# A change to a kernel

A Trainium2 kernel in Tile. Each change is traced through the code before it is run; then its result is given, and at the end why.

## The inputs

From the reference program:

~~~python
D_MODEL = 1024
BATCH = 1
SEQ = 512
DEPTH = 2
GRID_W = 64
CTX_LEN = 256
HEAD_DIM = 64
A_HEADS = 6
A_KV = 2
B_HEADS = 4
B_QK_DIM = HEAD_DIM // 2
C_HEADS = 6
C_KV = 2
MIX_WIDTH = (A_HEADS + B_HEADS + C_HEADS) * HEAD_DIM
IN_WIDTHS = (A_HEADS * HEAD_DIM, A_KV * HEAD_DIM, A_KV * HEAD_DIM,
             B_HEADS * HEAD_DIM, B_HEADS * HEAD_DIM, B_HEADS * HEAD_DIM,
             C_HEADS * HEAD_DIM, C_KV * HEAD_DIM, C_KV * HEAD_DIM)
IN_WIDTH = sum(IN_WIDTHS)
D_FF = -(-(8 * D_MODEL) // (3 * 256)) * 256
WINDOW = 128
Q_BLOCK = 128
ROPE_THETA = 10000.0
EPS = 1e-6
NEG_INF = -1e30
kernel_name = 'hybrid_parallel_heads_dit_block'
_drawn_inputs = setup_inputs
def setup_inputs(seed: int = 0) -> dict:
    key = jax.random.key(seed)
    ks = jax.random.split(key, 24)
    D = D_MODEL
    def nrm(k, shape, scale):
        return jax.random.normal(k, shape, jnp.float32) * scale
    return {
        'x': nrm(ks[0], (BATCH, SEQ, D), 1.0),
        'c': nrm(ks[1], (BATCH, D), 1.0),
        'ctx': nrm(ks[2], (BATCH, CTX_LEN, D), 1.0),
        'c_ctx': nrm(ks[3], (D,), 1.0),
        'w_ada': nrm(ks[4], (DEPTH, D, 6 * D), 0.5 * D ** -0.5),
        'b_ada': nrm(ks[5], (DEPTH, 6 * D), 0.02),
        'g_attn': 1.0 + nrm(ks[6], (DEPTH, D), 0.05),
        'g_ffn': 1.0 + nrm(ks[7], (DEPTH, D), 0.05),
        'w_in': nrm(ks[8], (DEPTH, D, IN_WIDTH), D ** -0.5),
        'g_q': 1.0 + nrm(ks[9], (DEPTH, HEAD_DIM), 0.05),
        'g_k': 1.0 + nrm(ks[10], (DEPTH, HEAD_DIM), 0.05),
        'lam_q1': nrm(ks[11], (DEPTH, B_QK_DIM), 0.1),
        'lam_k1': nrm(ks[12], (DEPTH, B_QK_DIM), 0.1),
        'lam_q2': nrm(ks[13], (DEPTH, B_QK_DIM), 0.1),
        'lam_k2': nrm(ks[14], (DEPTH, B_QK_DIM), 0.1),
        'g_subln': 1.0 + nrm(ks[15], (DEPTH, HEAD_DIM), 0.05),
        'sink_logit': nrm(ks[16], (DEPTH, C_HEADS), 0.5),
        'w_out': nrm(ks[17], (DEPTH, MIX_WIDTH, D), MIX_WIDTH ** -0.5),
        'w_ff1': nrm(ks[18], (DEPTH, D, D_FF), D ** -0.5),
        'w_ff3': nrm(ks[19], (DEPTH, D, D_FF), D ** -0.5),
        'w_ff2': nrm(ks[20], (DEPTH, D_FF, D), D_FF ** -0.5),
        'g_final': 1.0 + nrm(ks[21], (D,), 0.05),
    }
def setup_inputs(seed=0):
    import zlib
    import numpy as np
    out = dict(_drawn_inputs(seed))
    spreads = {}
    factors = {'g_attn': 7.139,
     'g_q': 8.0,
     'g_k': 8.0,
     'lam_q1': 5.791,
     'lam_k1': 8.0,
     'lam_q2': 8.0,
     'lam_k2': 8.0,
     'g_subln': 6.975,
     'sink_logit': 8.0}
    for name, (base, spread) in spreads.items():
        noise = np.random.default_rng([zlib.crc32(name.encode()), seed]).standard_normal(out[name].shape)
        drawn = base * np.exp(spread * noise) if base else spread * noise
        out[name] = jnp.asarray(drawn.astype(out[name].dtype))
    for name, factor in factors.items():
        out[name] = (out[name] * factor).astype(out[name].dtype)
    return out
~~~

## The kernel

This version passes the check below. Parts that the changes do not touch are left out, as marked.

~~~python
import heapq
import math
from contextlib import ExitStack, contextmanager
from itertools import product
import numpy as np
import concourse.bass as bass
import concourse.tile as tile
from concourse import mybir
from concourse._compat import with_exitstack
F32 = mybir.dt.float32
F32R = mybir.dt.float32r
AF = mybir.ActivationFunctionType
ALU = mybir.AluOpType
AX = mybir.AxisListType
PSUM = bass.MemoryType.PSUM
DRAM = bass.MemoryType.DRAM
D = 1024
KT = 8
SEQ = 512
CTX = 256
NX = 4
NC = 2
FF_CUT = (0, 2, 3, 4, 6)
LEAD = {"proj": 205, "ada": 60, "out": 74, "ff": 39, "else": 100}
ORDER = ["ddd P0 dd P1 dBdd P2 BeABeeAeBededBAABABAeeBeeeeeeeCAAACCCCCAC",
         "P1 P0 B P2 ABBBCAACAABCCCAAB"]
FF_TAIL = (4, 4)
WINO = (0, 1)
HOMES = ({'pt': 8, 's': 4}, {'pt': 6, 's': 4})
FF_ADA = "dddd"
PV_RUN = {"A": 2, "B": 2, "C": 2}
QK_AHEAD = 238
ADA_AHEAD = 300
SM_AHEAD = 39
DFF = 2816
FT = DFF // 128
EPS = 1e-6
MASKED = -1e30
COLS = {("a", "q"): (0, 384), ("a", "k"): (384, 128),
        ("b", "q0"): (640, 128), ("b", "q1"): (768, 128), ("b", "k"): (896, 256),
        ("c", "q"): (1408, 384), ("c", "k"): (1792, 128)}
SWITCH = 0.095
MODE_AHEAD = 30
SA = 0.125
SB = 32.0 ** -0.5
SLOTS = {"u": 39, "pt": 8, "s": 7, "y": 24, "rb": 2, "S": 2, "T": 4, "ropeG": 1}
class _Op:
    __slots__ = ("pos", "alts", "deps", "tiles", "dma", "gate", "tag", "boost",
                 "users", "left", "banks", "ready", "end", "eng", "calls", "at", "cost", "name", "mode", "port")
class _Queue:
    def __init__(self, plan, eng):
        self.plan, self.eng = plan, eng.split("|")
    def __getattr__(self, method):
        def record(*args, **kw):
            self.plan.any([(e, "tensor_copy" if method == "copy" and e != "act" else method, args, kw)
                           for e in self.eng])
        return record
class Plan:
    AFTER = {"pe": 0.2, "act": 0.14, "dve": 0.13, "pool": 0.07, "sp": 0.9}
    def __init__(self, nc, given):
        self.real = {"pe": nc.tensor, "act": nc.scalar, "dve": nc.vector, "pool": nc.gpsimd, "sp": nc.sync}
        self.given = {a.tensor.name for a in given}
        self.ops, self.acc, self.tile_tag = [], {}, {}
        self.first, self.last, self.alloc, self.by_rows = {}, {}, {}, set()
        self.label, self.lead, self.group = "", LEAD["else"], None
    def queue(self, eng):
        return _Queue(self, eng)
    def tile(self, pool, shape, dt, tag, name):
        t = pool.tile(shape, dt, tag=tag, name=name)
        self.tile_tag[t.tensor.name] = tag
        return t
    @contextmanager
    def together(self):
        self.group = []
        yield
        ops, self.group = self.group, None
        self.add([(o[0], None, o) for o in ops])
    @staticmethod
    def is_ap(a):
        return hasattr(a, "ap") and hasattr(a, "tensor")
    def region(self, ap):
        shape, dims = ap.tensor.shape, list(ap.ap)
        if ap.space == DRAM:
            g = max(1, int(np.prod(shape)) // 256)
            a = ap.offset // g
            b = (ap.offset + sum(s * (n - 1) for s, n in dims)) // g
            return ((1 << (b - a + 1)) - 1) << a
        row = int(np.prod(shape[1:]))
        g = max(1, row // 64)
        p0, f0 = divmod(ap.offset, row)
        p1 = p0 + dims[0][1]
        free = sorted((tuple(d) for d in dims[1:]), reverse=True)
        inner = 1
        while free and free[-1][0] <= inner:
# ... lines 95 to 105 left out
    def banks(self, ap):
        g = max(1, int(np.prod(ap.tensor.shape[1:])) // 64)
        w, m = 512 // g, self.region(ap)
        masks = [((1 << w) - 1) << (b + 130 * q) for q in range(4) for b in range(0, 64, w)]
        return [bank for bank in masks if m & bank]
# ... lines 111 to 135 left out
    def shares_port(self, eng, method, args, kw):
        if eng == "pool":
            return method != "dma_start"
        if eng != "dve" or method == "memset":
            return False
        ins = [a for a in args[1:] if self.is_ap(a) and a.space != PSUM and int(np.prod(a.shape[1:])) > 1]
        if method.startswith("tensor_scalar") or method == "tensor_copy":
            return bool(ins) and args[0].space != PSUM
        return len(ins) > 1
    def any(self, alts):
        if self.group is not None:
            self.group.append(alts[0])
        else:
            self.add([(a[0], a, None) for a in alts])
    def add(self, alts):
# ... lines 151 to 158 left out
        op.mode = calls[0][2][0].shape[0] if calls[0][0] == "pe" else 0
# ... lines 160 to 163 left out
        deps, tiles, banks = set(), set(), set()
        for eng, _, args, kw in calls:
# ... lines 166 to 173 left out
            todo = []
            if eng == "pe" and kw.get("start", True):
                ws, _ = self.acc.setdefault(args[0].tensor.name, ([], []))
                m = sum(self.banks(args[0]))
                deps.update(o for o, mm in ws if mm & m and o < op.pos and self.ops[o].alts[0][0] == "pe")
            for aps, wr in ((reads, False), (writes, True)):
                for ap in aps:
                    name = ap.tensor.name
# ... lines 182 to 188 left out
                    if wr:
                        deps.update(o for o, mm in rs if mm & m)
                    todo.append((name, m, wr))
            for name, m, wr in todo:
                ws, rs = self.acc[name]
# ... lines 194 to 196 left out
                else:
                    rs.append((op.pos, m))
                if name in self.tile_tag:
                    tiles.add(name)
        deps.discard(op.pos)
        op.deps, op.tiles, op.banks = deps, tiles, banks
        for t in tiles:
            self.first.setdefault(t, op.pos)
            self.last[t] = op.pos
        self.ops.append(op)
    def schedule(self):
        ops, n = self.ops, len(self.ops)
        to_go = {}
        for op in ops:
            op.users, op.left, op.ready = [], len(op.deps), 0.0
            for d in op.deps:
                ops[d].users.append(op)
            for t in op.tiles:
                to_go[t] = to_go.get(t, 0) + 1
        level = {tag: np.zeros(n + 1, np.int32) for tag in SLOTS}
        for t, a in self.first.items():
            level[self.tile_tag[t]][a:self.last[t] + 1] += 1
        for tag, lv in level.items():
            if lv.max() > SLOTS[tag]:
                raise ValueError(f"{tag}: {lv.max()} tiles alive of {SLOTS[tag]} at {ops[int(lv.argmax())].tag}")
        slots = {tag: [0.0] * b for tag, b in SLOTS.items()}
        t_end = dict.fromkeys(to_go, 0.0)
        free_at = dict.fromkeys(self.real, 0.0)
        cand = {e: [] for e in self.real}
        dma_free, now, frontier = 0.0, 0.0, 0
        mode, port = 128, 0.0
        done, order = [False] * n, []
        bank_end = {}
        def after_others(op, e):
            return max((end for b in op.banks for e2, end in bank_end.get(b, {}).items() if e2 != e), default=0.0)
        def offer(op):
            for k, (e, c, _) in enumerate(op.alts):
                heapq.heappush(cand[e], (op.pos - op.boost, op.pos, k, c))
# ... lines 235 to 237 left out
        while len(order) < n:
            best = None
            for e in sorted(free_at, key=free_at.get):
# ... lines 241 to 244 left out
                while heap and len(seen) < 250:
                    item = heapq.heappop(heap)
                    op = ops[item[1]]
                    if done[item[1]]:
                        continue
                    seen.append(item)
                    if e == "pe" and soon is not None and item[0] > soon[1][0] + MODE_AHEAD and soon[0] <= t0 + SWITCH + 1e-9:
                        break
# ... lines 253 to 262 left out
                    for t in op.tiles:
                        if t not in self.alloc:
                            need.setdefault(self.tile_tag[t], []).append(t)
                    fits = True
                    for tag, ts in need.items():
                        k = len(ts)
# ... lines 269 to 272 left out
                        at = max(at, sorted(slots[tag])[k - 1])
                        if b > frontier and level[tag][frontier:b].max() + k > SLOTS[tag]:
                            full[tag] = b
                            fits = False
# ... lines 277 to 288 left out
            op = ops[pos]
            done[pos] = True
            op.eng, op.calls, op.at, op.cost = e, op.alts[k][2], now, c
            for t in op.tiles:
# ... lines 293 to 303 left out
                op.end = now + c + self.AFTER[e]
            if e == "pe":
                mode = op.mode
            if op.port[e]:
                port = now + c
            for b in op.banks:
                bank_end.setdefault(b, {})[e] = op.end
            order.append(op)
            for t in op.tiles:
                t_end[t] = max(t_end[t], op.end)
                to_go[t] -= 1
                if not to_go[t]:
                    tag = self.tile_tag[t]
                    slots[tag].append(t_end[t])
                    level[tag][self.alloc[t]:self.last[t] + 1] -= 1
            while frontier < n and done[frontier]:
                frontier += 1
            for u in op.users:
                u.left -= 1
                ue = u.alts[0][0]
                u.ready = max(u.ready, now + c if e == ue == "pe" else op.end + (0.08 if ue == "pe" else 0.0))
                if not u.left:
                    offer(u)
        return order
    def issue(self, tc):
        order = self.schedule()
        with tc.manual_schedule():
            for op in order:
                for e, method, args, kw in op.calls:
                    getattr(self.real[op.eng], method)(*args, **kw)
@with_exitstack
def dit_block(
    ctx: ExitStack,
    tc: tile.TileContext,
    x, c, ctx_in, c_ctx, w_ada, b_ada, g_attn, g_ffn, w_in, g_q, g_k,
    lam_q1, lam_k1, lam_q2, lam_k2, g_subln, sink_logit, w_out, w_ff1, w_ff3, w_ff2, g_final,
    k_ident, k_mask, k_ones, k_ropeA, k_ropeB,
    out,
):
    nc = tc.nc
    plan = Plan(nc, (
        x, c, ctx_in, c_ctx, w_ada, b_ada, g_attn, g_ffn, w_in, g_q, g_k, lam_q1, lam_k1, lam_q2, lam_k2,
        g_subln, sink_logit, w_out, w_ff1, w_ff3, w_ff2, g_final, k_ident, k_mask, k_ones, k_ropeA, k_ropeB, out))
    act, dve, pe, pool, sp = (plan.queue(e) for e in ("act", "dve", "pe", "pool", "sp"))
    act_dve, dve_pool = plan.queue("act|dve"), plan.queue("dve|pool")
    pools = {tag: ctx.enter_context(tc.tile_pool(name="p" + tag, bufs=SLOTS[tag])) for tag in ("u", "pt", "s", "y", "rb")}
    cp = ctx.enter_context(tc.tile_pool(name="cp", bufs=1))
    pools["S"] = ctx.enter_context(tc.tile_pool(name="pS", bufs=SLOTS["S"], space=PSUM))
    pools["T"] = ctx.enter_context(tc.tile_pool(name="pT", bufs=SLOTS["T"], space=PSUM))
    dr = ctx.enter_context(tc.tile_pool(name="dr", bufs=1, space=DRAM))
    cnt = [0]
    def nm(s):
        cnt[0] += 1
        return f"{s}{cnt[0]}_"
    def new(tag, shape, name, dt=F32):
        return plan.tile(pools[tag], [128] + list(shape), dt, tag, nm(name))
    def U(shape, dt=F32, name="u"):
        return new("u", shape, name, dt)
    def S2(shape, name="s", dt=F32):
        return new("s", shape, name, dt)
    def tiny(n):
        return new("y", [n], "t")
    def PT():
        return new("T", [512], "T")
    def PS():
        return new("S", [1024], "S")
    def C(shape, name, dt=F32):
        return cp.tile([128] + list(shape), dt, tag=name, name=name)
    def f(ap):
        return ap.bitcast(F32)
    def sub(eng, o, a, b):
        eng.tensor_tensor(o, a, b, ALU.subtract)
    plan.label = "const"
    prow = C([128], "prow")
    plan.by_rows.add(prow.tensor.name)
    sp.dma_start(prow[0:8], c.rearrange("b (k p) -> (b k) p", p=128))
    sp.dma_start(prow[8:16], c_ctx.rearrange("(k p) -> k p", p=128))
    ident = C([128], "ident")
    sp.dma_start(ident, k_ident)
    sp.dma_start(prow[16:32], g_attn.rearrange("l (k p) -> (l k) p", p=128))
    x_rows = []
    for i in range(2):
        x_rows.append(U([1024], name="x"))
        sp.dma_start(x_rows[i], x[0, 128 * i:128 * i + 128, :])
    brow = C([512], "brow")
    sp.dma_start(brow[0:24], b_ada.rearrange("l (j n) -> (l j) n", n=512))
    pcol = C([50], "pcol")
    def to_pcol(r0, r1):
        t = PT()
        pe.transpose(t[:, 0:r1 - r0], prow[r0:r1, :], ident[r0:r1, r0:r1])
        dve.tensor_copy(pcol[:, r0:r1], t[:, 0:r1 - r0])
    to_pcol(0, 32)
# ... lines 396 to 405 left out
    gscr = dr.tile([2, 2, 2, 1024], F32, tag="gscr", name="gscr")
    def ada_first(a, ps):
        for kt in range(KT):
            w = U([2, 256], name="wa")
            sp.dma_start(w, w_ada[0, kt * 128:kt * 128 + 128, 0:2048].rearrange("p (v n) -> p v n", v=2)[:, :, 256 * a:256 * a + 256])
            with plan.together():
                for g in range(4):
                    pe.matmul(ps[32 * g:32 * g + 32, 0:128], lhsT=cstat[:, kt, :],
                              rhs=w[:, g // 2, 128 * (g % 2):128 * (g % 2) + 128], start=(kt == 0), stop=False)
        R = ada_bias(ps[:, 0:128], [(2 * (g // 2) + a // 2, 256 * (a % 2) + 128 * (g % 2)) for g in range(4)])
        q = vector_cols(R, ps[:, 256:512])
        norm_coefs([t[:, 2 * a:2 * a + 2] for t in mods[0, 0]], q[:, 0:2], q[:, 2:4], pcol[:, 16 + 2 * a:18 + 2 * a])
    def ada_bias(ps, parts):
        n = ps.shape[1]
        with plan.together():
            for g, (j, c0) in enumerate(parts):
                pe.matmul(ps[32 * g:32 * g + 32, :], lhsT=ident[0:24, j:j + 1].to_broadcast([24, 32]),
                          rhs=brow[0:24, c0:c0 + n], start=False, stop=True)
        R = S2([n], "R")
        act_dve.copy(R, ps)
        return R
    def new_coefs(tag):
        return tuple(C([8, 2], n + tag) for n in ("sc", "sh"))
    def norm_coefs(coef, qs, qc, gcol):
        sc, sh = coef
        dve.scalar_tensor_tensor(sc, qc, 1.0, gcol.rearrange("p (k o) -> p k o", o=1).to_broadcast(list(qc.shape)),
                                 op0=ALU.add, op1=ALU.mult)
        dve.tensor_copy(sh, qs)
    ada_eng = ["d"]
    def ada_vector(l, v, rs):
        accs, out = {}, []
        def add(lhsT, src):
            if not out:
                out.append(PT()[:, 0:256])
                first = True
            else:
                first = False
            with plan.together():
                for g in range(4):
                    pe.matmul(out[0][32 * g:32 * g + 32, :], lhsT=lhsT, rhs=src[:, 256 * g:256 * g + 256],
                              start=first, stop=False)
        for kt in range(KT):
# ... lines 448 to 451 left out
            else:
                for r in rs:
# ... lines 454 to 459 left out
                    else:
# ... lines 461 to 463 left out
                        else:
                            pool.tensor_tensor(tmp, w, col.to_broadcast([128, 1024]), ALU.mult)
                        pool.tensor_tensor(accs[r], accs[r], tmp, ALU.add)
            yield
# ... lines 468 to 470 left out
    def vector_cols(R, t):
        m = R.shape[1] // 128
        with plan.together():
            for j in range(m):
                pe.transpose(t[:, 128 * j:128 * j + 128], R[:, 128 * j:128 * j + 128], ident)
        q = C([4 * m, 2], nm("cols"))
        dve.tensor_copy(q.rearrange("p (g j) r -> p g j r", j=m),
                        t[:, 0:128 * m].rearrange("p (j g r) -> p g j r", j=m, r=32)[:, :, :, 0:2])
        return q
    def gate_write(l, w, R):
        for g in range(4):
            sp.dma_start(gscr[l, w, :, 256 * g:256 * g + 256], R[32 * g:32 * g + 2, :])
    def gate_read(l, w, r):
        gts = []
        for hf in range(2):
            gt = new("pt", [512], "gate")
            sp.dma_start(gt, gscr[l, w, r:r + 1, 512 * hf:512 * hf + 512].to_broadcast([128, 512]))
            gts.append(gt)
        return gts
    mods = {}
    def ada_run(l, vs, rs):
        q = {}
        for v in vs:
            R = yield from ada_vector(l, v, rs)
            if v in (2, 5):
                gate_write(l, v // 3, R)
            else:
                q[v] = vector_cols(R, PT())
            if v in (1, 4):
                mods[l, v // 3] = new_coefs(f"{v}_{l}")
                norm_coefs(mods[l, v // 3], q[v - 1], q[v], pcol[:, (16, 32)[v // 3] + 8 * l:(24, 40)[v // 3] + 8 * l])
    def ada_later():
        yield from ada_run(0, (5,), (0, 1))
        yield from ada_run(1, range(2), (0, 1))
        yield from ada_run(1, range(2, 6), (0,))
    def split_w(load, shape, scale=None):
        st = U(shape, name="ws")
        load(st)
        for part, s in scale or ():
            dve_pool.tensor_tensor(st[:, part], st[:, part], s, ALU.mult)
        hi = U(shape, F32R, "wh")
        act_dve.copy(hi, st)
        lo = U(shape, F32R, "wl")
        sub(dve, lo, st, f(hi))
        return hi, lo
    def row_rstd(xt, junk):
        ss = tiny(1)
        act.activation(junk, xt, AF.Square, accum_out=ss)
        ms = tiny(1)
        dve.tensor_scalar(ms, ss, 1.0 / D, EPS, op0=ALU.mult, op1=ALU.add)
        rs = tiny(1)
        pool.tensor_tensor(rs, ms, mhalf[:, 0:1], ALU.pow)
        return rs
    def new_hT(with_ctx=True):
        hx = [[U([2, 512], F32R, name="hx") for _ in range(2)] for _ in range(4)]
        hc = [[U([4, 256], F32R, name="hc") for _ in range(2)] for _ in range(2)] if with_ctx else None
        return hx, hc
    def norm_rows(xt):
        xn = new("u", [1024], "xn")
        rs = row_rstd(xt, xn)
        dve.tensor_scalar_mul(xn, xt, rs)
        return xn
    def norm_cols(xns, i0, r, coef, hT, wide=False, kts=range(KT)):
# ... lines 534 to 536 left out
        per = min((1024 if wide else 512) // n, len(kts))
        cols = slice(128 * i0, 128 * i0 + n)
        for k0 in range(kts[0], kts[-1] + 1, per):
            t = (PS if wide else PT)()
            t = t.rearrange("p (k n) -> p k n", n=n)
            for k in range(per):
                with plan.together():
                    for a, xn in enumerate(xns):
                        pe.transpose(t[:, k, 128 * a:128 * a + 128], xn[:, 128 * (k0 + k):128 * (k0 + k) + 128], ident)
            for h0 in range(0, per, 512 // n):
                t2 = S2([512 // n, n], "t2")
# ... lines 548 to 554 left out
                for k in range(0, 512 // n, g):
# ... lines 556 to 558 left out
                    sub(dve_pool, lo, t2[:, k:k + m, :], f(hi))
    def h_stat(hT, r, i, kt, hl):
        hx, hc = hT
        if r == 0:
            return hx[kt // 2][hl][:, kt % 2, 128 * i:128 * i + 128]
        return hc[kt // 4][hl][:, kt % 4, 128 * i:128 * i + 128]
    tiles = [(0, i) for i in range(NX)] + [(1, i) for i in range(NC)]
    plan.label = "x0"
    def load_rows(r, i):
        t = U([1024], name="x")
        sp.dma_start(t, (x if r == 0 else ctx_in)[0, 128 * i:128 * i + 128, :])
        return norm_rows(t)
    xt0 = {(0, i): norm_rows(x_rows[i]) for i in range(2)}
    xscr = dr.tile([NX + NC, 128, 1024], F32, tag="xscr", name="xscr")
    for l in range(2):
# ... lines 574 to 576 left out
        def proj_load(l, segs, k2s=range(4)):
            pieces = {}
            for k2 in k2s:
                def load(st, k2=k2):
                    o = 0
                    for c0, n in segs:
                        sp.dma_start(st[:, :, o:o + n],
                                     w_in[l, 256 * k2:256 * k2 + 256, c0:c0 + n].rearrange("(k p) n -> p k n", p=128))
                        o += n
                pieces[k2] = split_w(load, [2, 512])
            return pieces
        def proj_tile(t, pieces, r, i, kts=range(KT)):
            for kt in kts:
                wh, wl = (p[:, kt % 2, :] for p in pieces[kt // 2])
                with plan.together():
                    for n, (hl, w) in enumerate(((0, wh), (0, wl), (1, wh))):
                        pe.matmul(t, lhsT=h_stat(hT, r, i, kt, hl), rhs=w,
                                  start=(kt == 0 and n == 0), stop=(kt == KT - 1 and n == 2))
        def proj_run(pieces, use_tiles, evac):
            for r, i in use_tiles:
                t = PT()
                proj_tile(t, pieces, r, i)
                evac(r, i, t)
        VSEGS = [(512, 128), (1152, 256), (1920, 128)]
        V = []
        def v_block(h, kb):
            return V[kb // 2][:, kb % 2, 64 * h:64 * h + 64]
        def evac_v(r, i, t):
            kb = i if r == 0 else NX + i
            act_dve.copy(V[kb // 2][:, kb % 2, :], t)
# ... lines 607 to 639 left out
        def proj_chunk(ch):
            segs = []
            for seg in chunks[ch]:
                c0, n = COLS[seg]
                if segs and sum(segs[-1]) == c0:
                    segs[-1] = (segs[-1][0], segs[-1][1] + n)
                else:
                    segs.append((c0, n))
            has_k = any(part == "k" for _, part in chunks[ch])
            proj_run(proj_load(l, segs), (tiles if ch < 2 else ctx_first) if has_k else tiles[:NX], evac_qk(ch))
# ... lines 650 to 653 left out
        else:
# ... lines 655 to 673 left out
            sinkb = C([2, 6], "sinkb")
            sp.dma_start(sinkb.rearrange("p l h -> p (l h)"), sink_logit.rearrange("(o l) h -> o (l h)", o=1).to_broadcast([128, 12]))
            nsink = C([2, 6], "nsink")
            dve.tensor_scalar_mul(nsink, sinkb, -1.0)
            gqk = C([2, 2, 64], "gqk")
            for a, src in enumerate((g_q, g_k)):
                sp.dma_start(gqk[:, :, a, :], src.rearrange("(o l) d -> o l d", o=1).to_broadcast([128, 2, 64]))
            dve.tensor_scalar_mul(gqk[:, :, 0, :], gqk[:, :, 0, :], SA)
            lamt = C([2, 2, 2, 32], "lamt")
            for a, (s1, s2) in enumerate(((lam_q1, lam_q2), (lam_k1, lam_k2))):
                for b, src in enumerate((s1, s2)):
                    sp.dma_start(lamt[:, :, a, b, :], src.rearrange("(o l) d -> o l d", o=1).to_broadcast([128, 2, 32]))
            lamp = C([2, 2, 32], "lamp")
            dve.tensor_tensor(lamp, lamt[:, :, 0], lamt[:, :, 1], ALU.mult)
# ... lines 688 to 697 left out
        plan.label = f"rope{l}"
        ropeG = plan.tile(cp, [128, 2, NX, 2, 64], F32, "ropeG", f"ropeG{l}")
        for a in range(2):
            dve_pool.tensor_tensor(ropeG[:, a, :, 0, :], ropeA[:, :, 0, :],
                                   gqk[:, l, a:a + 1, :].to_broadcast([128, NX, 64]), ALU.mult)
            gsl = gqk[:, l, a, :].rearrange("p (b h e) -> p b h e", b=2, h=2)
            dst = ropeG[:, a, :, 1, :].rearrange("p t (b h e) -> p t b h e", b=2, h=2)
            src = ropeA[:, :, 1, :].rearrange("p t (b h e) -> p t b h e", b=2, h=2)
            for hf in range(2):
                for b in range(2):
                    dve_pool.tensor_tensor(dst[:, :, b, hf, :], src[:, :, b, hf, :],
                                           gsl[:, b, 1 - hf:2 - hf, :].to_broadcast([128, NX, 16]), ALU.mult)
        raws = {}
        def raw_tile(ch, r, i):
            key = (ch, r, i // 2)
            if key not in raws:
                raws[key] = U([2, 512], name="raw")
            return raws[key][:, i % 2, :]
        def raw(grp, part, r, i):
            ch, o, n = where[grp, part]
            return raw_tile(ch, r, i)[:, o:o + n]
        def rot(dst, src, tab, nh, hw):
            w = 4 * hw
            tb = tab.rearrange("p c (o w) -> p c o w", o=1)
            t1 = S2([nh * w], "t1")
            dve_pool.tensor_tensor(t1.rearrange("p (n w) -> p n w", w=w), src.rearrange("p (n w) -> p n w", w=w),
                                   tb[:, 0].to_broadcast([128, nh, w]), ALU.mult)
            t2 = S2([nh * w], "t2")
            s4 = src.rearrange("p (n b h e) -> p n b h e", b=2, h=2, e=hw)
            d4 = t2.rearrange("p (n b h e) -> p n b h e", b=2, h=2, e=hw)
            sn = tab[:, 1].rearrange("p (o b h e) -> p o b h e", o=1, b=2, h=2, e=hw)
            for hf in range(2):
                dve_pool.tensor_tensor(d4[:, :, :, hf, :], s4[:, :, :, 1 - hf, :],
                                       sn[:, :, :, hf, :].to_broadcast([128, nh, 2, hw]), ALU.mult)
            dve_pool.tensor_tensor(dst, t1, t2, ALU.add)
        def evac_qk(ch):
            def ev(r, i, t):
# ... lines 735 to 740 left out
                for grp, part, o, n in rest:
# ... lines 742 to 747 left out
                    else:
                        runs.append([grp, o, o + n])
                if r == 0:
                    for grp, o, e in runs:
# ... lines 752 to 754 left out
        def evac_a(r, i, t, dst, parts):
# ... lines 756 to 770 left out
            dve.tensor_tensor(xn.rearrange("p (h d) -> p h d", d=64), raw_.rearrange("p (h d) -> p h d", d=64),
                              rs.rearrange("p (h o) -> p h o", o=1).to_broadcast([128, nh, 64]), ALU.mult)
            for _, part, o, n in parts:
                a, nh = int(part == "k"), n // 64
                src = xn[:, o - c0:o - c0 + n]
                if r == 0:
                    rot(dst[:, o:o + n], src, ropeG[:, a, i], nh, 16)
                else:
                    dve_pool.tensor_tensor(dst[:, o:o + n].rearrange("p (h d) -> p h d", d=64),
                                           src.rearrange("p (h d) -> p h d", d=64),
                                           gqk[:, l, a:a + 1, :].to_broadcast([128, nh, 64]), ALU.mult)
        def run_transposes(jobs, i):
            for j0 in range(0, len(jobs), 4):
                t = PT()
                part = jobs[j0:j0 + 4]
                with plan.together():
                    for j, (src, _, _) in enumerate(part):
                        pe.transpose(t[:, 128 * j:128 * j + 128], src, ident)
                j = 0
                while j < len(part):
# ... lines 791 to 797 left out
        def stack_ac(grp):
            Qx = [U([2, 512], F32R, name="qx") for _ in range(3)]
            Kx = [U([2, 512], F32R, name="kx") for _ in range(2)]
            Qc = [U([4, 256], F32R, name="qc") for _ in range(2)] if not last else None
            Kc = U([4, 256], F32R, name="kc")
            for r, i in tiles:
                jobs = []
                if r == 0 or not last:
                    stq = U([6, 2, 64], F32R, name="stq")
                    rq = raw(grp, "q", r, i).rearrange("p (h d) -> p h d", d=64)
                    act_dve.copy(stq[:, :, 0, :], rq)
                    sub(dve_pool, stq[:, :, 1, :], rq, f(stq[:, :, 0, :]))
                    for h in (0, 3, 1, 4, 2, 5):
                        dst, m = (Qx[h % 3], h // 3) if r == 0 else (Qc[h % 3 // 2], h % 3 % 2 * 2 + h // 3)
                        jobs.append((f(stq[:, h]).rearrange("p s d -> p (s d)"), dst, m))
                rk = raw(grp, "k", r, i).rearrange("p (h d) -> p h d", d=64)
                stk = S2([2, 2, 64], "stk", F32R)
                act_dve.copy(stk[:, :, 0], rk)
                sub(dve_pool, stk[:, :, 1], rk, f(stk[:, :, 0]))
                for g in range(2):
                    jobs.append((f(stk[:, g]).rearrange("p s d -> p (s d)"), Kx[0] if r == 0 else Kc, g))
                run_transposes(jobs, i)
                if i == (NX, NC)[r] - 1:
                    src, dst = Kx if r == 0 else (Kc[:, 0:2], Kc[:, 2:4])
                    for h in range(2):
                        sp.dma_start(f(dst[64 * h:64 * h + 64]), f(src[64 - 64 * h:128 - 64 * h]))
            return Qx, Qc, Kx, Kc
        def stack_b(p):
            Qx = [U([2, 512], F32R, name="bqx") for _ in range(2)]
            Kx = [U([2, 512], F32R, name="bkx") for _ in range(2)]
            Qc = U([4, 256], F32R, name="bqc") if not last else None
            Kc = U([4, 256], F32R, name="bkc")
            for r, i in tiles:
                t, n = PT(), 0
                for part, xs, cs in (("q", Qx, Qc), ("k", Kx, Kc)):
                    if part == "q" and r == 1 and last:
                        continue
                    rw = raw("b", f"q{p}", r, i) if part == "q" else raw("b", "k", r, i)[:, 128 * p:128 * p + 128]
                    rw = rw.rearrange("p (m d) -> p m d", d=32)
                    st = S2([4, 2, 32], "stb" + part, F32R)
                    act_dve.copy(st[:, :, 0, :], rw)
                    sub(dve_pool, st[:, :, 1, :], rw, f(st[:, :, 0, :]))
                    with plan.together():
                        for j in range(2):
                            pe.transpose(t[:, n + 128 * j:n + 128 * j + 128],
                                         f(st[:, 2 * j:2 * j + 2]).rearrange("p m s d -> p (m s d)"), ident)
                    whole = [xs[h] if r == 0 else cs[:, 2 * h:2 * h + 2] for h in range(2)]
                    for h in range(2):
                        own = slice(64 * h, 64 * h + 64)
                        act_dve.copy(whole[h][own, :, 128 * i:128 * i + 128],
                                     t[own, n:n + 256].rearrange("p (m n) -> p m n", n=128))
                    if i == (NX, NC)[r] - 1:
                        for h in range(2):
                            a, b = 64 * h, 64 - 64 * h
                            if part == "q":
                                sp.dma_start(f(whole[h][b:b + 64]), f(whole[h][a:a + 64]))
                            else:
                                sp.dma_start(f(whole[h][b:b + 32]), f(whole[h][a + 32:a + 64]))
                                sp.dma_start(f(whole[h][b + 32:b + 64]), f(whole[h][a:a + 32]))
                    n += 256
            return Qx, [Qc], Kx, Kc
        O = {}
        def o_cols(kt, n, r, c0, w):
            g, W = (2, 512) if r == 0 else (4, 256)
            if (r, kt // g) not in O:
                O[r, kt // g] = U([g, W], name="o")
            return O[r, kt // g][:, kt % g:kt % g + n, c0:c0 + w]
        def neg_max(ng, s):
            dve.tensor_reduce(ng, s, axis=AX.X, op=ALU.max, negate=True)
        def inverse(rsum, n):
            rr = tiny(n)
            dve.reciprocal(rr, rsum)
            return rr
        def scale_rows(P, s):
            plan.any([("dve", "tensor_scalar_mul", (P, P, s), {}),
                      ("act", "activation", (P, P, AF.Identity), {"scale": s})])
        def spread(rps, o, rr, n):
            rb = new("rb", [6, 64], "rb")
            dve_pool.tensor_copy(rb[:, 0:2 * n], rr.rearrange("p (h o) -> p h o", o=1).to_broadcast([128, 2 * n, 64]))
            for j in range(n):
                pe.matmul(rps[:, o + 128 * j:o + 128 * j + 128],
                          lhsT=rb[:, 2 * j:2 * j + 2].rearrange("p h d -> p (h d)"), rhs=ident, start=True, stop=True)
        def pv_pair(acc, Ps, off, heads, kbs):
            kbs = list(kbs)
            for n0, run in pv_runs(kbs, PV_RUN["B" if heads[0] in (2, 4) else "A"]):
                pts = []
                for n in run:
                    t = PT()
                    with plan.together():
                        for h in range(2):
                            for i in range(2):
                                pe.transpose(t[:, 256 * h + 128 * i:256 * h + 128 * i + 128],
                                             Ps[h][i][:, off + 128 * n:off + 128 * n + 128], ident)
                    pt = new("pt", [2, 256], "pt")
                    act_dve.copy(pt, t.rearrange("p (h n) -> p h n", h=2))
                    pts.append(pt)
                with plan.together():
                    for n, pt in zip(run, pts):
                        for h in range(2):
                            pe.matmul(acc[64 * h:64 * h + 64, 0:256], lhsT=v_block(heads[h], kbs[n]), rhs=pt[:, h, :],
                                      start=(n == 0), stop=(n == len(kbs) - 1))
        def pv_runs(kbs, size):
            m = -(-len(kbs) // size)
            cuts = [len(kbs) * k // m for k in range(m + 1)]
            return [(a, range(a, b)) for a, b in zip(cuts, cuts[1:])]
        def units(pairs):
            for p in pairs:
                for r, i0 in ((0, 0), (0, 2)) if last else ((0, 0), (0, 2), (1, 0)):
                    yield p, r, i0
        def q_block(stk, j, g, r, i):
            Qx, Qc = stk[:2]
            return (Qx[j][:, g] if r == 0 else Qc[j // 2][:, j % 2 * 2 + g])[:, 128 * i:128 * i + 128]
        def score_pair(r, products, rsums):
            Ps = [new("u", [768], "P") for _ in range(2)]
            if r == 1:
                t = PS()[:, 0:512]
                for a, prods in enumerate(products):
                    with plan.together():
                        for n, (q, _, kc) in enumerate(prods):
                            pe.matmul(t[:, 256 * a:256 * a + 256], lhsT=q, rhs=kc,
                                      start=(n == 0), stop=(n == len(prods) - 1))
                ng = tiny(2)
                neg_max(ng, t.rearrange("p (a n) -> p a n", a=2))
                for a in range(2):
                    act.activation(Ps[a][:, 512:768], t[:, 256 * a:256 * a + 256], AF.Exp, bias=ng[:, a:a + 1],
                                   accum_out=rsums[a])
                return Ps
            for a, prods in enumerate(products):
                s = PS()
                with plan.together():
                    for n, (q, kx, kc) in enumerate(prods):
                        first, final = n == 0, n == len(prods) - 1
                        pe.matmul(s[:, 0:512], lhsT=q, rhs=kx, start=first, stop=final)
                        pe.matmul(s[:, 512:768], lhsT=q, rhs=kc, start=first, stop=final)
                ng = tiny(1)
                neg_max(ng, s[:, 0:768])
                act.activation(Ps[a], s[:, 0:768], AF.Exp, bias=ng, accum_out=rsums[a])
            return Ps
        def attn_a():
            stk = stack_ac("a")
            yield
            Kx, Kc = stk[2:]
            for p, r, i0 in units(range(3)):
                k0 = 0 if r == 0 else 512
                Ps, rsum = ([], []), tiny(4)
                for j in range(2):
                    prods = []
                    for g in range(2):
                        q = q_block(stk, p, g, r, i0 + j)
                        prods.append([(q, Kx[hl][:, g], Kc[:, 2 * hl + g]) for hl in range(2)])
                    pair = score_pair(r, prods, [rsum[:, 2 * j + g:2 * j + g + 1] for g in range(2)])
                    rr = inverse(rsum[:, 2 * j:2 * j + 2], 2)
                    for g in range(2):
                        scale_rows(pair[g][:, k0:768], rr[:, g:g + 1])
                        Ps[g].append(pair[g])
                acc = PT()
                pv_pair(acc, Ps, k0, (0, 1), range(k0 // 128, 6))
                act_dve.copy(o_cols(p, 1, r, 128 * i0, 256)[:, 0], acc[:, 0:256])
                yield
        def attn_b():
            for p, r, i0 in units(range(2)):
                if r == 0 and i0 == 0:
                    stk = stack_b(p)
                    Kx, Kc = stk[2:]
                    yield
                k0 = 0 if r == 0 else 512
                Ps, rsum = ([], []), tiny(4)
                for j in range(2):
                    r1, r2 = rsum[:, 2 * j:2 * j + 2], tiny(2)
                    pairs = []
                    for hh in range(2):
                        prods = [[(q_block(stk, m % 2, m // 2, r, i0 + j), Kx[m % 2][:, m // 2], Kc[:, m % 2 * 2 + m // 2])]
                                 for m in (2 * hh, 2 * hh + 1)]
                        pairs.append(score_pair(r, prods, [r1[:, hh:hh + 1], r2[:, hh:hh + 1]]))
                    rr2 = inverse(r2, 2)
                    cf = tiny(2)
                    dve.scalar_tensor_tensor(cf, r1, nlam[:, l:l + 1], rr2, op0=ALU.mult, op1=ALU.mult)
                    for hh, (P1, P2) in enumerate(pairs):
                        dve.scalar_tensor_tensor(P1[:, k0:768], P2[:, k0:768], cf[:, hh:hh + 1], P1[:, k0:768],
                                                 op0=ALU.mult, op1=ALU.add)
                        Ps[hh].append(P1)
                acc = PT()
                pv_pair(acc, Ps, k0, (2 + 2 * p, 3 + 2 * p), range(k0 // 128, 6))
                sq = S2([256], "sqb")
                act.activation(sq, acc[:, 0:256], AF.Square)
                for j in range(2):
                    pe.matmul(acc[:, 256 + 2 * j:258 + 2 * j], lhsT=sq[:, 128 * j:128 * j + 128], rhs=hsel, start=True, stop=True)
                w = tiny(4)
                dve.scalar_tensor_tensor(w, rsum, EPS, rsum, op0=ALU.mult, op1=ALU.mult)
                ms = tiny(4)
                dve.scalar_tensor_tensor(ms, acc[:, 256:260], 1.0 / 64, w, op0=ALU.mult, op1=ALU.add)
                rs = tiny(4)
                pool.tensor_tensor(rs, ms, mhalf[:, 0:4], ALU.pow)
                spread(acc, 256, rs, 2)
                rsb = S2([256], "rsb")
# ... lines 993 to 996 left out
        def attn_c():
            stk = stack_ac("c")
            yield
            Kx, Kc = stk[2:]
            sk, nsk = (a[:, l].rearrange("p (g j) -> p j g", g=2) for a in (sinkb, nsink))
            for r, i in ctx_first:
# ... lines 1003 to 1007 left out
                for j in range(3):
# ... lines 1009 to 1014 left out
                    for g in range(2):
                        q = q_block(stk, j, g, r, i)
                        s = ss[g]
                        with plan.together():
                            for hl in range(2):
                                pe.matmul(s[:, 0:256], lhsT=q, rhs=Kc[:, 2 * hl + g], start=(hl == 0), stop=(hl == 1))
                            if nl:
                                for hl in range(2):
                                    pe.matmul(s[:, 256:nk], lhsT=q, rhs=Kx[hl][:, g, 128 * b0:128 * b1],
                                              start=(hl == 0), stop=False)
                                pe.matmul(s[:, 256:nk], lhsT=identR, rhs=maskR[:, m0:m0 + nl], start=False, stop=True)
                        if r == 0:
                            ng = tiny(1)
# ... lines 1028 to 1033 left out
                    for g in range(2):
                        P = new("u", [640], "P")
                        c1 = slice(2 * j + g, 2 * j + g + 1)
                        act.activation(P[:, 0:nk], ss[g][:, 0:nk], AF.Exp, bias=n2[:, c1], accum_out=rsum[:, c1])
                        Ps[g].append(P)
                e = tiny(6)
                dve_pool.tensor_tensor(e.rearrange("p (j g) -> p j g", g=2), n2.rearrange("p (j g) -> p j g", g=2), sk, ALU.add)
                act.activation(e, e, AF.Exp)
                dve_pool.tensor_tensor(rsum, rsum, e, ALU.add)
                rr = inverse(rsum, 6)
                for j in range(3):
                    for g in range(2):
                        scale_rows(Ps[g][j][:, 0:nk], rr[:, 2 * j + g:2 * j + g + 1])
                acc = PT()
                kbs = [4, 5] + list(range(b0, b1))
                for n0, run in pv_runs(kbs, PV_RUN["C"]):
                    pts = {}
                    for n in run:
                        for g in range(2):
                            t = PT()
                            with plan.together():
                                for j in range(3):
                                    pe.transpose(t[:, 128 * j:128 * j + 128], Ps[g][j][:, 128 * n:128 * n + 128], ident)
                            pts[n, g] = new("pt", [384], "pt")
                            act_dve.copy(pts[n, g], t[:, 0:384])
                    with plan.together():
                        for n in run:
                            for g in range(2):
# ... lines 1062 to 1087 left out
        plan.label = f"out{l}"
        gates = [gate_read(l, 0, r) for r in range(1 if last else 2)]
        wo = []
        plan.lead = LEAD["out"]
        for kt in range(KT):
            r0, r1 = ((64 * kt, 64 * kt + 192) if kt < 3 else (128 * kt, 128 * kt + 64) if kt < 5
                      else (640 + 64 * (kt - 5), 832 + 64 * (kt - 5)))
            def load(st):
                sp.dma_start(st[0:64], w_out[l, r0:r0 + 64, :])
                sp.dma_start(st[64:128], w_out[l, r1:r1 + 64, :])
            wo.append(split_w(load, [1024]))
        plan.lead = LEAD["else"]
        hx, hc = hT = new_hT(not last)
        for r, i in ctx_first:
# ... lines 1102 to 1110 left out
            for k in range(0, KT, g):
                src = o_cols(k, g, r, 128 * i, 128)
                act_dve.copy(oh[:, k:k + g], src)
                sub(dve_pool, ol[:, k:k + g], src, f(oh[:, k:k + g]))
            ps = [PT(), PT()]
            for j, kt in enumerate(range(KT)):
                with plan.together():
                    for n, (st, wl) in enumerate(((oh, 0), (oh, 1), (ol, 0))):
                        for hf in range(2):
                            pe.matmul(ps[hf], lhsT=st[:, kt], rhs=wo[kt][wl][:, 512 * hf:512 * hf + 512],
                                      start=(j == 0 and n == 0), stop=(j == KT - 1 and n == 2))
            for hf in range(2):
                xv = xt[:, 512 * hf:512 * hf + 512]
                tmp = S2([512], "ag")
                dve.tensor_tensor(tmp, ps[hf], gates[r][hf], ALU.mult)
                dve_pool.tensor_tensor(xv, xv, tmp, ALU.add)
            sp.dma_start(xscr[NX * r + i], xt)
            plan.label = f"normF{l}"
            norm_cols([norm_rows(xt)], i, r, mods[l, 1], hT)
        ncol = 768 if not last else 512
        def ff_weights(ft):
            ws = []
            for src in (w_ff1, w_ff3):
                def load(st, src=src):
                    sp.dma_start(st, src[l, :, 128 * ft:128 * ft + 128].rearrange("(k p) n -> p k n", p=128))
                ws.append(split_w(load, [8, 128]))
            return ws
        def ff_up(w, s, part):
            c0, n = ((0, 512), (512, 256), (0, 256), (256, 256))[part]
            wh, wl = w
            for kt in range(KT):
                with plan.together():
                    for n_, (ww, hl) in enumerate(((wh, 0), (wh, 1), (wl, 0))):
                        rhs = hc[kt // 4][hl][:, kt % 4, :] if part == 1 else hx[kt // 2][hl][:, kt % 2, c0:c0 + n]
                        pe.matmul(s[:, c0:c0 + n], lhsT=ww[:, kt, :], rhs=rhs,
                                  start=(kt == 0 and n_ == 0), stop=(kt == KT - 1 and n_ == 2))
        def ff_gate(hs, sg):
            dve.tensor_tensor(sg[:, :ncol], sg[:, :ncol], hs[:, :ncol], ALU.mult)
            gh = new("u", [768], "gh", F32R)
            act_dve.copy(gh[:, :ncol], sg[:, :ncol])
            gl = new("u", [768], "gl", F32R)
            sub(dve, gl[:, :ncol], sg[:, :ncol], f(gh[:, :ncol]))
            return gh, gl
        def ff_w2(ft, scale=None):
            def load2(st):
                sp.dma_start(st, w_ff2[l, 128 * ft:128 * ft + 128, :])
            return split_w(load2, [1024], scale=scale)
        def ff_down(gs, w2s, r, i):
            c0 = 128 * i if r == 0 else 512 + 128 * i
            ps = [PT(), PT()]
            for hfs, (k, ((gh, gl), (wh, wl))) in product(((0, 1),) if len(gs) == 1 else ((0,), (1,)),
                                                          enumerate(zip(gs, w2s))):
                with plan.together():
                    for n, (gg, w) in enumerate(((gh, wh), (gh, wl), (gl, wh))):
                        for hf in hfs:
                            pe.matmul(ps[hf], lhsT=gg[:, c0:c0 + 128], rhs=w[:, 512 * hf:512 * hf + 512],
                                      start=(k == 0 and n == 0), stop=(k == len(gs) - 1 and n == 2))
            return ps
        def halves(ap):
            return [ap[:, 512 * hf:512 * hf + 512] for hf in range(2)]
        def split_s(src, shape):
            hi = U(shape, F32R, "fh")
            act_dve.copy(hi, src)
            lo = U(shape, F32R, "fl")
            sub(dve, lo, src, f(hi))
            return hi, lo
        spare = []
        def wino_home(form, t):
            for tag, n in HOMES[l].items():
                if homes.get(tag, 0) < n and (tag != "pt" or form in (1, 5, 6)):
                    homes[tag] = homes.get(tag, 0) + 1
                    return new(tag, [512], "yw")
            if not spare:
                y = U([2, 512], name="yw")
                spare.extend((y[:, 1], y[:, 0]))
            return spare.pop()
        def wino_down(Ge, Go, ft, first):
# ... lines 1188 to 1211 left out
            def pair(h, j):
                return h[0][:, j], h[1][:, j]
# ... lines 1214 to 1217 left out
            S, T = U([2, n], name="S12"), U([2, 512], name="T12")
# ... lines 1219 to 1262 left out
        for ft in range(FT):
# ... lines 1264 to 1267 left out
            if l in WINO and 0 < ft <= FT - tail and ft % 2 == 0:
                wino = wino_down(*G, ft - 2, ft == 2)
                G = []
# ... lines 1271 to 1316 left out
        plan.lead = LEAD["else"]
        plan.label = f"ffE{l}"
# ... lines 1319 to 1362 left out
def _rope_table(width, grid_w=64):
    half = width // 4
    fr = np.float32(10000.0) ** (-np.arange(half, dtype=np.float32) / np.float32(half))
    t = np.arange(SEQ)
    ang = [(p.astype(np.float32)[:, None] * fr[None, :]).astype(np.float32) for p in (t // grid_w, t % grid_w)]
    cos = [np.cos(a.astype(np.float64)) for a in ang]
    sin = [np.sin(a.astype(np.float64)) for a in ang]
    tab = np.stack([np.concatenate([cos[0], cos[0], cos[1], cos[1]], 1),
                    np.concatenate([-sin[0], sin[0], -sin[1], sin[1]], 1)], 1)
    return np.ascontiguousarray(tab.reshape(NX, 128, 2, width).transpose(1, 0, 2, 3).astype(np.float32))
def _constants():
    i, j = np.arange(128)[:, None], np.arange(128)[None, :]
    left = np.where(j >= i, 0.0, MASKED)
    right = np.where(j <= i, 0.0, MASKED)
    return {
        "ident": np.eye(128, dtype=np.float32),
        "mask": np.concatenate([left, np.zeros((128, 128)), right], 1).astype(np.float32),
        "ones": np.kron(np.eye(2), np.ones((64, 64))).astype(np.float32),
        "ropeA": _rope_table(64),
        "ropeB": _rope_table(32),
    }
_INS = ['x', 'c', 'ctx', 'c_ctx', 'w_ada', 'b_ada', 'g_attn', 'g_ffn', 'w_in', 'g_q', 'g_k', 'lam_q1', 'lam_k1',
        'lam_q2', 'lam_k2', 'g_subln', 'sink_logit', 'w_out', 'w_ff1', 'w_ff3', 'w_ff2', 'g_final']
_OUTS = [((1, 512, 1024), 'float32')]
def kernel(**inputs):
# ... lines 1388 to 1396 left out
    for name, a in given:
        arrays[name] = a
        args.append(nc.dram_tensor(name, a.shape, _mybir.dt.from_np(a.dtype), kind="ExternalInput").ap())
    for i, (shape, dtype) in enumerate(_OUTS):
        dt = _mybir.dt.from_np(_np.dtype(dtype))
        args.append(nc.dram_tensor(f"out_{i}_dram", shape, dt, kind="ExternalOutput").ap())
# ... lines 1403 to 1408 left out
~~~

## The check

Each version is built for the chip and then run in the instruction-level simulator with its race detector on. The run must end, and the outputs must be finite and agree with the reference within bounds. A version can fail by a data race, a semaphore race, a deadlock, NaN or inf, wrong values, a read of memory that it has not written, or a refusal by the build. The simulator fills memory that was never written with NaN and refuses most reads of bytes that still belong to an earlier tile. Tile gives a tile its slot at its first write; tiles of one tag take their slots in the order in which the code first writes them, while other ready work may be reordered; a deadlock over slots is found when the kernel is built.

## Change 1, to the kernel above

~~~diff
--- before.py
+++ after.py
@@ -944,7 +944,7 @@
                     prods = []
                     for g in range(2):
                         q = q_block(stk, p, g, r, i0 + j)
-                        prods.append([(q, Kx[hl][:, g], Kc[:, 2 * hl + g]) for hl in range(2)])
+                        prods.append([(q[64 * hl:64 * hl + 64], Kx[0][64 * hl:64 * hl + 64, g], Kc[64 * hl:64 * hl + 64, g]) for hl in range(2)])
                     pair = score_pair(r, prods, [rsum[:, 2 * j + g:2 * j + g + 1] for g in range(2)])
                     rr = inverse(rsum[:, 2 * j:2 * j + 2], 2)
                     for g in range(2):
~~~

### Trace

1. The diff has one hunk, in `attn_a`.
   - Each head's product list keeps two entries.
   - Stationary operand: `q` (128 partitions) becomes `q[64 * hl:64 * hl + 64]`.
   - Image keys: `Kx[hl][:, g]` becomes `Kx[0][64 * hl:64 * hl + 64, g]`.
   - Context keys: `Kc[:, 2 * hl + g]` becomes `Kc[64 * hl:64 * hl + 64, g]`.
   - PSUM tiles of tag S receive the products. No tag, tile or start/stop flag changes.

2. Shapes. `q` is [128,128], so the slice is [64,128]. `Kx[0]` is [128,2,512], giving [64,512]. `Kc` is [128,4,256], giving [64,256]. For hl=0 all operands start at partition 0, and for hl=1 all start at 64. K is 64 on both sides and the output stays 128 partitions, N at most 512. The Trainium skill's TensorE page allows row positions 0/32/64/96 that match the operand starts. The operands are legal.

3. Who writes these bytes? `stack_ac` transposes `stq[:, h]`, flattened as `"p s d -> p (s d)"`, so partitions 0–63 hold q's high part and 64–127 its low part. `Kx[0]` and `Kc[:, 0:2]` get the same layout from `run_transposes` jobs with destination index g. The copy body is left out, but the previous version read these same slots in full. The swapped `Kx[1]` and `Kc[:, 2:4]` are still written by `sp.dma_start(f(dst[64 * h:64 * h + 64]), ...)` and are simply unread in group A now. No unwritten read arises, and tags keep the same tiles.

4. What is computed? Before: hl=0 gave qh·kh + ql·kl, and hl=1, with swapped keys, gave qh·kl + ql·kh. Now hl=0 gives qh·kh and hl=1 gives ql·kl. Both cross terms vanish. The remaining score has roughly the error of rounding q and k once to F32R. With `g_q` and `g_k` scaled by 8, scores run to tens or hundreds, so an absolute error enters the exponent of `AF.Exp`. The numbers stay finite, since the max subtraction `neg_max` uses the same scores. Whether the shift exceeds the check's bound cannot be computed here, but it is a real suspicion of wrong values.

5. PSUM order, r=0. For one head, `score_pair` issues four matmuls into `s`:
   - row tile 0 into `s[:, 0:512]` (first bank), start;
   - row tile 0 into `s[:, 512:768]` (second bank), start;
   - row tile 64 into the first bank, stop;
   - row tile 64 into the second bank, stop.

   Do the two writers of one bank have anything ordering them? In this path a same-row-tile matmul lies between them, which separates much of the streaming, though no wait is attached.

6. PSUM order, r=1, layer 0. `units` yields (1, 0) when not `last`, so this runs for p=0, 1 and 2. The tile is `t = PS()[:, 0:512]`, one bank. For a=0, hl=0 writes `t[:, 0:256]` from rows 0–63; the very next matmul, hl=1, accumulates into `t[:, 0:256]` from rows 64–127. Then a=1 does the same in `t[:, 256:512]`, again the same bank and all four quadrants. Rows 0–63 and 64–127 are different row groups, which the TensorE page says run concurrently with starts about 4 ns apart, so 256 columns of writes overlap.

7. Does anything close that? `plan.together()` records the matmuls as one op issued back to back, and `Plan` places no waits. Tile gives two TensorE instructions queue order only, which does not suffice across row tiles of one tiling mode. The Trainium skill's PSUM page says different row tiles may not access one bank at the same time, that software must synchronise them, and that it raises `PSUM_COLLISION` or gives silently wrong sums. Before the change both writers used all 128 rows, so they could not be concurrent; that protection went with the slices.

8. Remaining: `op.mode` reads the output's partition count, still 128, so scheduling is unaffected by that line. The `region` body is partly left out; narrower reads still lie in the same tiles. Nothing suggests a deadlock, and no semaphore line changes.

9. Weighing. The unordered row-tile writes into one PSUM bank occur on every schedule, first in layer 0's group A scores, before outputs can be compared. The lost cross terms come second, as a value fault visible only at the end, of a size not settled here. The forecast is a PSUM bank conflict between TensorE writes, with wrong values as the alternative should the detector leave PE against PE alone.

Verdict before the run: it fails with a data race (chance of passing: 6 in 100).

### Result

The version failed with a data race.

~~~text
PsumBankConflict: PSUM bank conflict (core 0): PE WRITE(S439__544) and the earlier PE WRITE(S439__544) both use PSUM bank 2, partitions 0-31, and nothing orders them: the earlier instruction is PE instruction #939 and engine PE is only synchronized with PE instructions through #932. PSUM collision: two Tensor Engine matmuls from different row tiles (stationary operands at SBUF partitions 0 and 64, tiling mode 64x128) write the same PSUM bank quadrant (partitions 0-127 and 0-127) without ordering. The PE array runs different row tiles of one tiling mode concurrently; on trn2 this is NRT error 1004 (PSUM_COLLISION) at 4 or more fp32 columns per matmul and silently wrong sums at 1-2 columns.
Prior Instruction I-5196 :  PE Matmult wait:S[Activation_49]>=169 out=[dt.float32@S439__544_set:[[1024, 128], [1, 512]]] in=[dt.float32r@kx355__460_set:[[1024, 64], [1, 512]], dt.float32r@qx352__457_set:[[1024, 64], [1, 128]]] start_tensor_calc=True stop_tensor_calc=False tile_size=(64, 128) tile_position=(0, 0) 
Current Instruction I-5198 :  PE Matmult out=[dt.float32@S439__544_set:[[1024, 128], [1, 512]]] in=[dt.float32r@kx355__460_set+65536:[[1024, 64], [1, 512]], dt.float32r@qx352__457_set+65536:[[1024, 64], [1, 128]]] start_tensor_calc=False stop_tensor_calc=True tile_size=(64, 128) tile_position=(64, 0) 
~~~

## Why change 1 failed

Another version passed the same check. Against the failing version (the hunks that bear on the fault; 3 others are left out):

~~~diff
--- before.py
+++ after.py
@@ -944,7 +944,7 @@
                     prods = []
                     for g in range(2):
                         q = q_block(stk, p, g, r, i0 + j)
-                        prods.append([(q[64 * hl:64 * hl + 64], Kx[0][64 * hl:64 * hl + 64, g], Kc[64 * hl:64 * hl + 64, g]) for hl in range(2)])
+                        prods.append([(q, Kx[hl][:, g], Kc[:, 2 * hl + g]) for hl in range(2)])
                     pair = score_pair(r, prods, [rsum[:, 2 * j + g:2 * j + g + 1] for g in range(2)])
                     rr = inverse(rsum[:, 2 * j:2 * j + 2], 2)
                     for g in range(2):
~~~

The changed line in `attn_a` cuts each head's product into `q[64 * hl:64 * hl + 64]` and matching key slices, so hl=0 uses SBUF partitions 0–63 and hl=1 partitions 64–127. `score_pair` issues hl=0 to `s[:, 0:512]`, hl=0 to `s[:, 512:768]`, then hl=1 to the same two ranges with `start=False`. I-5196 has `tile_position=(0, 0)` and writes the first range of S439__544; I-5198 has `tile_position=(64, 0)` and accumulates into that same bank, all 128 partitions. PE is synchronized with its own instructions only through #932, and the earlier writer is #939.

`plan.together()` adds no wait; queue order does not order different row tiles of one tiling mode. That rule comes from the message, and the Trainium skill's PSUM page states it too: software must synchronise such writes. The page measured error 1004 at four or more fp32 columns; here there are 512. A chip is therefore exposed to harm where the streams overlap, most plainly in the r=1 path, whose two writers are adjacent (not run).

In the passing kernel the same `score_pair` lines take full 128-partition operands, hence no separate row tiles. The repair's `prods.append([(q, Kx[hl][:, g], Kc[:, 2 * hl + g]) for hl in range(2)])` restores that, a cure rather than a silencing.

The trace in hindsight. The forecast was right. Step 7 decided it: two half-row matmuls into one bank have queue order only. Step 5 left open whether the matmul between the two writers is enough; the message shows that, for the checker, it is not, and that this r=0 pair is met first, before the adjacent r=1 pair of step 6 (not run). The same message closes step 9's doubt about PE against PE. Step 3 rested partly on the left-out copy in `run_transposes`. Step 4's second fault, the lost qh·kl and ql·kh terms, is absent from the passing version, which reads the swapped `Kx[1]` and `Kc[:, 2:4]` again; whether that loss alone would break the bound was not run.

To carry over. When a change slices matmul operands to partitions 0–63 and 64–127, check whether both halves accumulate into one PSUM bank: queue order on TensorE does not order different row tiles of one tiling mode, for the checker even with a matmul to another bank between them.
